# A change to a kernel

A Trainium2 kernel in raw Bass. Each change is traced through the code before it is run; then its result is given, and at the end why.

## The inputs

From the reference program:

~~~python
D_MODEL = 1024
BATCH = 1
SEQ = 1024
DEPTH = 2
CHUNK = 64
N_MIXERS = 2
N_A_LAYERS = (DEPTH + 1) // 2
N_B_LAYERS = DEPTH // 2
RMS_EPS = 1e-6
A_HEAD_DIM = 128
A_HEADS = D_MODEL // A_HEAD_DIM
A_SUB = 16
A_NSUB = CHUNK // A_SUB
B_HEAD_DIM = 64
B_Q_HEADS = D_MODEL // B_HEAD_DIM
B_KV_HEADS = 2
B_GROUP = B_Q_HEADS // B_KV_HEADS
B_KV_WIDTH = B_KV_HEADS * B_HEAD_DIM
WINDOW = 128
WINDOW_CHUNKS = WINDOW // CHUNK
B_IN_WIDTH = D_MODEL + 2 * B_KV_WIDTH + D_MODEL
kernel_name = "hybrid_hgrn2_swa_sink_alibi_sandwich"
_drawn_inputs = setup_inputs
def setup_inputs(seed: int = 0) -> dict:
    key = jax.random.key(seed)
    ks = jax.random.split(key, 12)
    s = D_MODEL ** -0.5
    return {
        "x": jax.random.normal(ks[0], (BATCH, SEQ, D_MODEL), jnp.float32),
        "norm_pre": 1.0 + 0.02 * jax.random.normal(ks[1], (DEPTH, D_MODEL), jnp.float32),
        "norm_post": 1.0 + 0.02 * jax.random.normal(ks[2], (DEPTH, D_MODEL), jnp.float32),
        "a_w_in": s * jax.random.normal(ks[3], (N_A_LAYERS, D_MODEL, 4 * D_MODEL), jnp.float32),
        "a_lb_logits": 0.5 * jax.random.normal(ks[4], (N_A_LAYERS, D_MODEL), jnp.float32),
        "a_norm": 1.0 + 0.02 * jax.random.normal(ks[5], (N_A_LAYERS, D_MODEL), jnp.float32),
        "a_w_out": s * jax.random.normal(ks[6], (N_A_LAYERS, D_MODEL, D_MODEL), jnp.float32),
        "b_w_in": s * jax.random.normal(ks[7], (N_B_LAYERS, D_MODEL, B_IN_WIDTH), jnp.float32),
        "b_sinks": 0.5 * jax.random.normal(ks[8], (N_B_LAYERS, B_Q_HEADS), jnp.float32),
        "b_w_out": s * jax.random.normal(ks[9], (N_B_LAYERS, D_MODEL, D_MODEL), jnp.float32),
    }
def setup_inputs(seed=0):
    import zlib
    import numpy as np
    out = dict(_drawn_inputs(seed))
    spreads = {}
    factors = {'a_norm': 2.851, 'b_sinks': 3.059}
    for name, (base, spread) in spreads.items():
        noise = np.random.default_rng([zlib.crc32(name.encode()), seed]).standard_normal(out[name].shape)
        drawn = base * np.exp(spread * noise) if base else spread * noise
        out[name] = __import__('jax').numpy.asarray(drawn.astype(out[name].dtype))
    for name, factor in factors.items():
        out[name] = (out[name] * factor).astype(out[name].dtype)
    return out
~~~

## The kernel

This version passes the check below. Parts that the changes do not touch are left out, as marked.

~~~python
from collections import namedtuple
import numpy as np
import concourse.bass as bass
from concourse import mybir
F32 = mybir.dt.float32
F32R = mybir.dt.float32r
I32 = mybir.dt.int32
ALU = mybir.AluOpType
ACT = mybir.ActivationFunctionType
AX_X = mybir.AxisListType.X
P = 128
D = 1024
T = 1024
KB = D // P
X_SLOTS = 4
TB = T // P
HALF = 512
# ... lines 18 to 22 left out
HEADS = D // P
A_BLOCKS = 4
A_COLUMN = (D, 0, 3 * D, 2 * D)
DH = 64
KV = 2
NJ = 4
B_KV_BLOCKS = 2
GATE_COLUMN = D + 2 * KV * DH
MASKED = -1.0e30
FIRST_A = 0
# ... lines 33 to 38 stand in the diff
          b_w_out, identity, score_masks, alibi, out, x1_store):
    ds = bass.ds
    at = [(nc.sbuf_base + 31) // 32 * 32]
# ... lines 42 to 67 left out
    split_hi = sb("split_hi", [P, 2, KB, P], F32R)
    split_lo = sb("split_lo", [P, 2, KB, P], F32R)
# ... lines 70 to 83 left out
    woA_hi, woA_lo = z("woA_hi", [P, KB, D], F32R), z("woA_lo", [P, KB, D], F32R)
# ... lines 85 to 117 left out
    hB_hi, hB_lo = z("hB_hi", [P, KB, T], F32R), z("hB_lo", [P, KB, T], F32R)
    z = zoned(zone2)
    woB_hi, woB_lo = z("woB_hi", [P, KB, D], F32R), z("woB_lo", [P, KB, D], F32R)
# ... lines 121 to 127 left out
    ps = nc.alloc_psum_tensor("ps", [P, 8, HALF], F32)
    proj_ps = [ps[:, 0:2, :], ps[:, 2:4, :]]
# ... lines 130 to 132 left out
    names = """
# ... lines 134 to 139 left out
        hi_ready lo_ready odd_lo_ready block_done last_half
        f_abs f_exp f_log f_neg_ready f_neg_exp f_neg_log log_f_ready log_nf_ready k_gate_ready
        log_f_full b_ready silu_q_ready gate_ready val_ready val_turned val_tok_ready
        k_dec_turned k_dec_tok_ready d3_ready e3q_ready e3k_ready q3_ready k3_ready d21_ready e21_ready
        k2_ready k1_ready dq1_ready eq1_ready q1_ready eb_ready dkd_ready ekd_ready decay_ready
# ... lines 145 to 151 stand in the diff
        exped sum_ready inverse_ready probs_ready probs_turned
        probs_t_ready pv_done o_ready
    """.split()
    S = namedtuple("Semaphores", names)(*(nc.alloc_semaphore(n) for n in names))
    raw_loaded = (S.raw_loaded0, S.raw_loaded1)
# ... lines 157 to 164 stand in the diff
    def raw_part(m):
        return w_raw[:, m % 2].rearrange("p a b -> p (a b)").rearrange("p (a b) -> p a b", a=2)
    def first(value):
        return isinstance(value, int) and value == 0
    def row_tile(dram, t):
        return dram[0, ds(t * P, P), :].rearrange("p (k n) -> p k n", k=KB)
    def mixed_tile(t):
        return mixed[:, :, ds(t * P, P)]
# ... lines 173 to 183 left out
    with nc.Block() as block:
        @block.sync
        def _(sp):
            a_cols = a_w_in[0].rearrange("(k p) n -> p k n", p=P)
            b_cols = b_w_in[0].rearrange("(k p) n -> p k n", p=P)
            def load(slot, source, n):
                if not (isinstance(n, int) and n < 2):
                    sp.wait_ge(raw_loaded[slot], 16)
                    sp.wait_ge(S.lo_ready, n - 1)
                sp.dma_start(w_raw[:, slot], source).then_inc(raw_loaded[slot], 16)
            def a_head(h, first_block=0):
                for j in range(first_block, A_BLOCKS):
                    column = h * P + A_COLUMN[j]
# ... lines 197 to 209 stand in the diff
            def load_x(t):
                sp.dma_start(x_in[:, t], x[0, t * P:(t + 1) * P, :]).then_inc(x_in_loaded[t], 16)
            load_x(0)
            sp.dma_start(gain_in[:], gain_row(norm_pre, 0)).then_inc(S.gain_in_loaded, 16)
# ... lines 214 to 216 left out
            load(1, a_cols[:, :, ds(A_COLUMN[1], P)], FIRST_A + 1)
            load_x(3)
# ... lines 219 to 232 stand in the diff
            pool.dma_start(masks[:], score_masks).then_inc(S.const_loaded, 16)
            with nc.allow_non_contiguous_dma("columns of 1024 numbers"):
# ... lines 235 to 238 left out
                for blk in range(2):
                    pool.dma_start(sink[blk * DH:(blk + 1) * DH],
                                   b_sinks[0].rearrange("(j b e) -> b j e", j=NJ, b=2)[blk]
                                   .partition_broadcast(DH)).then_inc(S.const_loaded, 16)
            for t in range(X_SLOTS, TB):
                pool.wait_ge(S.in_scaled, t - X_SLOTS + 1)
                pool.dma_start(x_in[:, t % X_SLOTS], x[0, t * P:(t + 1) * P, :]).then_inc(x_in_loaded[t], 16)
# ... lines 246 to 251 stand in the diff
            def load_resid(source, layer, t, slot):
                pool.wait_ge(S.mix_lo_ready, t + (TB * layer + 1))
                pool.dma_start(mixed_tile(t), row_tile(source, t)).then_inc(resid_loaded[slot], 16)
            def store(target, layer, t, stored):
                pool.wait_ge(S.x1_ready, t + (TB * layer + 1))
                pool.dma_start(row_tile(target, t), mixed_tile(t)).then_inc(stored, 16)
# ... lines 258 to 265 left out
            pool.wait_ge(S.out_tile_done, TB)
# ... lines 267 to 285 left out
            def bands(g):
# ... lines 287 to 296 left out
                cols = slice(g * DH, (g + 1) * DH)
                pool.tensor_copy(v_band[:, 1:NCH:2, :], v_tok[:, :, cols])
# ... lines 299 to 308 stand in the diff
            with pool.Fori(1, TB // 2) as i:
                for slot in range(2):
# ... lines 311 to 316 left out
        def _(pe):
# ... lines 318 to 321 left out
            def three_pass(dst, w_hi, w_lo, v_hi, v_lo, start, stop):
                pe.matmul(dst, w_hi, v_hi, start=start, stop=False)
                pe.matmul(dst, w_lo, v_hi, start=False, stop=False)
                return pe.matmul(dst, w_hi, v_lo, start=False, stop=stop)
            def project(slot, half, h_hi, h_lo, rows=range(KB)):
                toks = slice(half * HALF, (half + 1) * HALF)
                for k in rows:
                    last = three_pass(proj_ps[slot][:, half, :], split_hi[:, slot, k, :], split_lo[:, slot, k, :],
                                      h_hi[:, k, toks], h_lo[:, k, toks], k == 0, k == KB - 1)
                return last
# ... lines 332 to 337 left out
            for j in range(2):
                pe.wait_ge(S.lo_ready, j + 1)
# ... lines 340 to 344 left out
            for j in range(2):
                project(j, 1, hA_hi, hA_lo).then_inc(S.block_done, 1)
            pe.wait_ge(S.ones_set, 1)
            pe.wait_ge(S.zeros_set, 4)
            def turn_values(p):
                pe.wait_ge(S.val_ready, p + 1)
                turn(val, mix_flat[0]).then_inc(S.val_turned, 1)
            def turn_keys(p):
                pe.wait_ge(S.k_dec_ready, p + 1)
                turn(k_dec, mix_flat[1]).then_inc(S.k_dec_turned, 1)
            def level(k, q, dst, done):
# ... lines 356 to 358 left out
                last.then_inc(done, 1)
            def level3(p):
                pe.wait_ge(S.q3_ready, p + 1)
                pe.wait_ge(S.k3_ready, p + 1)
                pe.wait_ge(S.val_tok_ready, p + 1)
                level(k3, q3, mix_flat[0], S.level3_done)
            def updates(p):
                pe.wait_ge(S.val_tok_ready, p + 1)
                pe.wait_ge(S.k_dec_tok_ready, p + 1)
                for r in range(NPAIR - 1):
                    cols = slice(r * P, (r + 1) * P)
                    last = pe.matmul(mix_flat[1][:, cols], k_dec[:, cols], val[:, cols], start=True, stop=True)
                last.then_inc(S.update_done, 1)
            def level2(p):
                pe.wait_ge(S.k2_ready, p + 1)
                pe.wait_ge(S.level3_kept, p + 1)
                level(k2, q3, mix_flat[0], S.level2_done)
            def level1(p):
                pe.wait_ge(S.k1_ready, p + 1)
                pe.wait_ge(S.q1_ready, p + 1)
                pe.wait_ge(S.state_step, p * (NPAIR - 1) + (NPAIR - 1))
                level(k1, q1, mix_flat[1], S.level1_done)
            def level0(p):
                pe.wait_ge(S.k_dec_a_ready, p + 1)
                pe.wait_ge(S.q_dec_b_ready, p + 1)
                pe.wait_ge(S.level2_kept, p + 1)
                for r in range(NPAIR):
                    last = pe.matmul(mix_ps[0][0:CHUNK, 0, r * CHUNK:(r + 1) * CHUNK], k_dec_a[:, r, :],
                                     q_dec_b[:, r, :], start=True, stop=True)
                last.then_inc(S.level0_done, 1)
            def outputs(p):
                pe.wait_ge(S.level1_kept, p + 1)
                pe.wait_ge(S.level0_kept, p + 1)
                pe.wait_ge(S.q_dec_ready, p + 1)
                for r in range(NPAIR):
                    cols = slice(r * P, (r + 1) * P)
                    last = pe.matmul(mix_flat[1][:, cols], val[:, cols], scores[:, r, :], start=True, stop=r == 0)
                    if r:
                        last = pe.matmul(mix_flat[1][:, cols], state[:, r - 1, :], q_dec[:, cols],
                                         start=False, stop=True)
                last.then_inc(S.o_done, 1)
            def means(p):
                pe.wait_ge(S.o_squared, p + 1)
                for half in range(2):
                    last = pe.matmul(mix_ps[0][:, half, :], ones[:], rstd[:, half * HALF:(half + 1) * HALF],
                                     start=True, stop=True)
                last.then_inc(S.mean_done, 1)
            def head_projections(h, between, first_block=0):
                free = ((S.gate_ready, 0), (S.val_ready, 0), (S.log_nf_ready, 1), (S.silu_q_ready, 1))
                for j in range(first_block, A_BLOCKS):
                    pe.wait_ge(S.lo_ready, h * A_BLOCKS + (j + 1))
                    sem, plus = free[j]
                    if plus or not first(h):
                        pe.wait_ge(sem, h + plus)
                    if j == 2:
                        pe.wait_ge(S.f_abs, h + 1)
                    for half in range(2):
                        last = project(j % 2, half, hA_hi, hA_lo)
                        if half == 1:
                            last.then_inc(S.block_done, 1)
                        elif j == A_BLOCKS - 1:
                            last.then_inc(S.last_half, 1)
                        for step in between[2 * j + half]:
                            step(h - 1)
            steps = ((turn_values, turn_keys), (level3, updates), (level2, level1), (level0,), (outputs,),
                     (means,), (), ())
# ... lines 425 to 475 stand in the diff
                    pe.wait_ge(S.q_odd_ready, p * 2 + 2)
                    pe.wait_ge(S.k_band_ready, p + 1)
                else:
                    pe.wait_ge(S.biased, p * 4 + c)
                for n in range(4):
                    for e, q in enumerate((q_even, q_odd)):
                        col = (2 * n + e) * P
                        last = pe.matmul(mix_flat[0][:, col:col + P], q[:, 4 * c + n].rearrange("p b q -> p (b q)"),
                                         k_band[:, 4 * c + n, :],
                                         start=True, stop=True)
                last.then_inc(S.logits_done, 1)
            def turn_probs(p, c):
                pe.wait_ge(S.probs_ready, p * 4 + (c + 1))
                if c:
                    pe.wait_ge(S.o_ready, p * 4 + c)
                src = logits[:, c % 2].rearrange("p n e k -> p (n e k)")
                turn(src, mix_flat[1]).then_inc(S.probs_turned, 1)
            def values_of(p, c):
                pe.wait_ge(S.probs_t_ready, p * 4 + (c + 1))
                if c == 0:
                    pe.wait_ge(S.v_band_ready, p + 1)
                for n in range(4):
                    for e in range(2):
                        last = pe.matmul(mix_ps[1][e * DH:(e + 1) * DH, 0, n * P:(n + 1) * P],
# ... lines 500 to 505 stand in the diff
            L, Tr, V = logits_of, turn_probs, values_of
            attention = ((), attn((L, 0)), (), attn((L, 1)), (), attn((Tr, 0), (L, 2)), attn((V, 0)), (),
                         attn((Tr, 1), (L, 3)), attn((V, 1)), (), attn((Tr, 2)), attn((V, 2)), (), attn((Tr, 3)),
                         attn((V, 3)))
            def step_projections(i, between):
                for j in range(4):
                    pe.wait_ge(S.lo_ready, i * 4 + (FIRST_B + 3 + j))
                    if j < 2:
                        if first(i):
                            pe.wait_ge((S.k_raw_ready, S.v_raw_ready)[j], 1)
                        else:
                            pe.wait_ge(S.q_even_ready, i * 2 + (j - 1))
                            pe.wait_ge(S.q_odd_ready, i * 2 + (j - 1))
                    else:
                        pe.wait_ge(S.gate_ready, i * 2 + (HEADS + j - 1))
                    for quarter in range(4):
                        rows = range(quarter % 2 * (KB // 2), (quarter % 2 + 1) * (KB // 2))
                        last = project(j % 2, quarter // 2, hB_hi, hB_lo, rows)
                        if quarter == 3:
                            last.then_inc(S.block_done, 1)
                        elif quarter == 1 and j == 3:
                            last.then_inc(S.last_half, 1)
                        for step in between[4 * j + quarter]:
                            step(i - 1)
# ... lines 530 to 544 stand in the diff
                nc.scalar.preload_act_table_set("natural_log_exp_and_others")
            def inverse_rms(source, junk, col, squared, logged, ready, n, loaded):
                act.wait_ge(S.cols_set, 2)
                for sem, value in loaded:
                    act.wait_ge(sem, value)
# ... lines 550 to 556 left out
            def split_block(n, slot, free):
                act.wait_ge(raw_loaded[slot], (n - slot) * 8 + 16)
                if free is not None:
                    act.wait_ge(*free)
                nc.scalar.copy(split_hi[:, slot], w_raw[:, slot]).then_inc(S.hi_ready, 1)
            def split_out_weights(layer, m, w_hi):
                n = (FIRST_AO, FIRST_BO)[layer]
                act.wait_ge(raw_loaded[m % 2], (n + m - m % 2) * 8 + 16)
                if m == 0:
                    act.wait_ge(S.last_half, (HEADS, HEADS + NJ)[layer])
                elif m == KB // 2:
                    act.wait_ge(S.block_done, (BLK_B, BLK_END)[layer])
                nc.scalar.copy(out_part(w_hi, m), raw_part(m)).then_inc(S.hi_ready, 1)
# ... lines 570 to 593 left out
            def value_buffer(p):
                act.wait_ge(S.block_done, p * A_BLOCKS + A_BLOCKS)
                nc.scalar.copy(val[:], flat(proj_ps[1])).then_inc(S.val_ready, 1)
            def values_by_token(p):
                act.wait_ge(S.val_turned, p + 1)
                nc.scalar.copy(val[:], mix_flat[0]).then_inc(S.val_tok_ready, 1)
            def keys_by_token(p):
                act.wait_ge(S.k_dec_turned, p + 1)
                nc.scalar.copy(k_dec[:], mix_flat[1]).then_inc(S.k_dec_tok_ready, 1)
# ... lines 603 to 637 left out
            def decays_far(h):
# ... lines 639 to 646 left out
                nc.scalar.activation(tmp1[:, 0:HALF], tmp1[:, 0:HALF], ACT.Exp).then_inc(S.eq1_ready, 1)
                act.wait_ge(S.dkd_ready, h + 1)
                nc.scalar.activation(tmp3[:], tmp3[:], ACT.Exp).then_inc(S.ekd_ready, 1)
            def keep_level0(p):
                act.wait_ge(S.level1_kept, p + 1)
                act.wait_ge(S.level0_done, p + 1)
                nc.scalar.copy(scores[0:CHUNK, :, CHUNK:P],
                               mix_ps[0][0:CHUNK, 0, :].rearrange("p (r c) -> p r c", c=CHUNK))\
                    .then_inc(S.level0_kept, 1)
            def square_output(p):
                act.wait_ge(S.o_done, p + 1)
                nc.scalar.activation(rstd[:], mix_flat[1], ACT.Square).then_inc(S.o_squared, 1)
            def inverse_head_rms(p):
                act.wait_ge(S.mean_done, p + 1)
                nc.scalar.activation(rstd[:], mix_flat[0], ACT.Ln, bias=eps_col[:]).then_inc(S.mean_logged, 1)
                act.wait_ge(S.mean_logged, p + 1)
                nc.scalar.activation(rstd[:], rstd[:], ACT.Exp, scale=-0.5).then_inc(S.rstd_ready, 1)
# ... lines 664 to 689 left out
            head(0, False, True)
            with act.Fori(1, HEADS - 1) as h:
# ... lines 692 to 703 stand in the diff
                nc.scalar.copy(split_hi[:, slot], mixed_tile(t)).then_inc(S.mix_hi_ready, 1)
            def norm_y(layer, t, slot, buffer):
                loaded = [(S.out_tile_done, t + (TB * layer + 1))]
# ... lines 707 to 710 left out
            def high_h(t, slot):
                act.wait_ge(S.h_turned, t + 1)
                nc.scalar.copy(hB_hi[:, :, ds(t * P, P)], mix_flat[slot].rearrange("p (k n) -> p k n", k=KB))\
                    .then_inc(S.h_hi_ready, 1)
# ... lines 715 to 725 stand in the diff
            with act.Fori(1, TB // 2 - 1) as i:
                for slot in range(2):
                    t = i * 2 + slot
                    split_mixed(0, t + 1, 1 - slot, ((S.out_tile_done, t),))
# ... lines 730 to 732 left out
            for t in (TB - 2, TB - 1):
                slot = t % 2
                if t + 1 < TB:
                    split_mixed(0, t + 1, 1 - slot, ((S.out_tile_done, t),))
# ... lines 737 to 746 stand in the diff
            nc.scalar.copy(v_raw[:], flat(proj_ps[1])).then_inc(S.v_raw_ready, 1)
            def next_blk(i, j):
                split_block(i * 4 + (FIRST_B + 2 + j), j % 2, (S.block_done, i * 4 + (BLK_B + j + 1)))
            def gate(i, blk):
                act.wait_ge(S.block_done, i * 4 + (BLK_B + 3 + blk))
                act.wait_ge(S.resid_stored, 16 * TB) if first(i) and blk == 0 else None
                nc.scalar.activation(mixed[:, ds(i * 2 + blk, 1), :].rearrange("p a n -> p (a n)"),
                                     flat(proj_ps[blk]), ACT.Silu).then_inc(S.gate_ready, 1)
            def even_queries(i, blk):
                act.wait_ge(S.zeroB_set, 4)
                act.wait_ge(S.block_done, i * 4 + (BLK_B + 5 + blk))
                if blk == 0 and not first(i):
                    act.wait_ge(S.logits_done, i * 4)
                nc.scalar.activation(q_even[0:DH, :, blk, :], by_chunk(proj_ps[blk])[0:DH], ACT.Copy, scale=DH ** -0.5)\
                    .then_inc(S.q_even_ready, 1)
# ... lines 762 to 777 left out
            def step(i, previous, following):
# ... lines 779 to 796 left out
            def values_by_token_b():
                act.wait_ge(S.v_turned, 1)
                nc.scalar.copy(v_tok[:].rearrange("p t d -> p (t d)"), mix_flat[1]).then_inc(S.v_tok_ready, 1)
            values_by_token_b()
            step(0, False, True)
# ... lines 802 to 823 stand in the diff
            split_mixed(1, 2, 0, ((S.out_tile_done, TB + 1), (S.o_ready, 4 * NJ - 2)))
            probs_by_key(last, 3)
            norm_y(1, 1, 1, y_last)
            split_mixed(1, 3, 1, ((S.out_tile_done, TB + 2),))
            norm_y(1, 2, 0, y_last)
            act.wait_ge(S.o_ready, 4 * NJ)
# ... lines 830 to 836 left out
        def _(dve):
            v = nc.vector
            def split_block(n, slot):
                dve.wait_ge(S.hi_ready, n + 1)
                v.tensor_tensor(split_lo[:, slot], w_raw[:, slot], split_hi[:, slot].bitcast(F32), ALU.subtract)\
                    .then_inc(S.lo_ready, 1)
# ... lines 843 to 849 stand in the diff
            dve.wait_ge(S.keep_ones, 1)
            v.memset(chunks(scan_keep)[:, :, 0:1], 0.0).then_inc(S.keep_set, 1)
# ... lines 852 to 857 left out
            def low_in(t):
                dve.wait_ge(S.in_hi_ready, t + 1)
                cols = slice(t * P, (t + 1) * P)
                v.tensor_tensor(hA_lo[:, :, cols], mix_flat[t % 2].rearrange("p (k n) -> p k n", k=KB),
                                hA_hi[:, :, cols].bitcast(F32), ALU.subtract).then_inc(S.in_lo_ready, 1)
# ... lines 863 to 870 left out
            v.tensor_tensor(lb_tmp[:], lb_tmp[:], lb_tmp[:], ALU.subtract).then_inc(S.bound_shifted, 1)
# ... lines 872 to 876 left out
            v.tensor_tensor(lb_col[:], lb_tmp[:], lb_tmp[:], ALU.subtract).then_inc(S.bound_prob, 1)
# ... lines 878 to 881 left out
            def keep(n, bank, done, kept, p):
# ... lines 883 to 885 left out
                dve.wait_ge(done, p + 1)
# ... lines 887 to 899 left out
            def forget_gate(h):
                f = flat(proj_ps[0])
                dve.wait_ge(S.block_done, h * A_BLOCKS + 1)
# ... lines 903 to 928 left out
            def near_operands(h):
# ... lines 930 to 952 left out
                v.tensor_tensor(chunks(tmp3), b_chunks[:, :, CHUNK - 1:CHUNK].broadcast_to([P, NCH, CHUNK]), b_chunks,
                                ALU.subtract).then_inc(S.dkd_ready, 1)
# ... lines 955 to 981 left out
            def norm_and_gate(p):
# ... lines 983 to 985 left out
                dve.wait_ge(S.gate_ready, p + 1)
                row = mixed[:, ds(p, 1), :].rearrange("p a n -> p (a n)")
                v.scalar_tensor_tensor(row, rstd[:], gn_col[:, ds(p, 1)], row, ALU.mult, ALU.mult)\
                    .then_inc(S.mixed_ready, 1)
            def head(h, previous, following):
# ... lines 991 to 1006 left out
                if following:
                    split_block(n + 4, 0)
                far_operands(h)
            head(0, False, True)
            with dve.Fori(1, HEADS - 1) as h:
# ... lines 1012 to 1029 stand in the diff
                    .then_inc(S.mix_lo_ready, 1)
            def add_y(layer, t, slot, buffer, gain):
                n = t + (TB * layer + 1)
                dve.wait_ge(S.y_rms, n)
                v.scalar_tensor_tensor(buffer[:, slot], flat(proj_ps[slot]), rms[:, slot:slot + 1], gain[:],
                                       ALU.mult, ALU.mult).then_inc(S.y_scaled, 1)
                dve.wait_ge(S.y_scaled, n)
                dve.wait_ge(resid_loaded[slot], (t - slot) * 8 + (64 * layer + 16))
                v.tensor_tensor(mixed_tile(t), buffer[:, slot].rearrange("p (k n) -> p k n", k=KB), mixed_tile(t),
                                ALU.add).then_inc(S.x1_ready, 1)
            def low_h(t, slot):
                dve.wait_ge(S.h_hi_ready, t + 1)
                cols = ds(t * P, P)
                v.tensor_tensor(hB_lo[:, :, cols], mix_flat[slot].rearrange("p (k n) -> p k n", k=KB),
                                hB_hi[:, :, cols].bitcast(F32), ALU.subtract).then_inc(S.h_lo_ready, 1)
            def scale_h(t, slot):
                dve.wait_ge(S.x1_rms, t + 1)
# ... lines 1047 to 1058 stand in the diff
            with dve.Fori(1, TB // 2 - 1) as i:
                for slot in range(2):
                    t = i * 2 + slot
                    split_mixed(0, t + 1, 1 - slot)
# ... lines 1063 to 1065 left out
            for t in (TB - 2, TB - 1):
                slot = t % 2
                if t + 1 < TB:
                    split_mixed(0, t + 1, 1 - slot)
# ... lines 1070 to 1079 stand in the diff
            dve.wait_ge(S.sinks_negated, 1)
            def odd_queries(i, blk):
                dve.wait_ge(S.zeroB_set, 4)
                dve.wait_ge(S.block_done, i * 4 + (BLK_B + 5 + blk))
                if blk == 0 and not first(i):
                    dve.wait_ge(S.logits_done, i * 4)
                v.tensor_scalar(q_odd[DH:P, :, blk, :], by_chunk(proj_ps[blk])[DH:P], DH ** -0.5, None, ALU.mult)\
                    .then_inc(S.q_odd_ready, 1)
            def shift(p, c):
# ... lines 1089 to 1101 left out
                rows = neg_max[:, buf].rearrange("p (n e) -> p n e", e=2)
                neg_sinks = sink[:, ds(p, 1), :].broadcast_to([P, 4, 2])
                v.scalar_tensor_tensor(rows, rows, -1.0, neg_sinks, ALU.mult, ALU.min).then_inc(S.max_ready, 1)
# ... lines 1105 to 1117 left out
            def gate_output(p, c):
                dve.wait_ge(S.pv_done, p * 4 + (c + 1))
                dve.wait_ge(S.gate_ready, p * 2 + (HEADS + 2))
# ... lines 1121 to 1125 left out
                last.then_inc(S.o_ready, 1)
            M, N, G = shift, normalise, gate_output
            def step(i, previous, following):
# ... lines 1129 to 1138 left out
                if following:
                    split_block(n + 4, 0)
                odd_queries(i, 0)
                attend((G, 3))
            step(0, False, True)
# ... lines 1144 to 1166 stand in the diff
            gate_output(last, 2)
            dve.wait_ge(S.gain_last_loaded, 16)
            add_y(1, 0, 0, y_last, gain_last)
            split_mixed(1, 2, 0)
# ... lines 1171 to 1195 left out
        for half in range(2):
# ... lines 1197 to 1218 left out
~~~

## The check

Each version is built for the chip and then run in the instruction-level simulator with its race detector on. The run must end, and the outputs must be finite and agree with the reference within bounds. A version can fail by a data race, a semaphore race, a deadlock, NaN or inf, wrong values, a read of memory that it has not written, or a refusal by the build. The simulator fills memory that was never written with NaN and refuses most reads of bytes that still belong to an earlier tile.

## Change 1, to the kernel above

~~~diff
--- before.py
+++ after.py
@@ -33,6 +33,7 @@
 FIRST_AO = FIRST_A + A_BLOCKS * HEADS
 FIRST_B = FIRST_AO + KB
 FIRST_BO = FIRST_B + B_KV_BLOCKS + 4 * NJ
+EARLY = (HEADS - 1, 2 * (NJ - 1))
 BLK_B = A_BLOCKS * HEADS
 BLK_END = BLK_B + B_KV_BLOCKS + 4 * NJ
 def build(nc, x, norm_pre, norm_post, a_w_in, a_lb_logits, a_norm, a_w_out, b_w_in, b_sinks,
@@ -145,7 +146,7 @@
         pair_decay_ready q_dec_b_ready q_dec_ready k_dec_a_ready k_dec_ready
         level3_done level2_done level1_done level0_done level3_kept level2_kept level1_kept level0_kept
         update_done state_step o_done o_squared mean_done mean_logged rstd_ready o_scaled mixed_ready
-        mix_hi_ready mix_lo_ready out_tile_done y_squared y_logged y_rms y_scaled x1_ready
+        early_hi_ready early_lo_ready mix_hi_ready mix_lo_ready out_tile_done y_squared y_logged y_rms y_scaled x1_ready
         x1_squared x1_logged x1_rms h_scaled h_turned h_hi_ready h_lo_ready
         k_raw_ready v_raw_ready v_turned v_tok_ready zeroB_set q_even_ready q_odd_ready
         k_band_ready v_swap_ready v_band_ready sinks_negated logits_done biased edge_masked max_part max_ready sink_shifted
@@ -157,8 +158,9 @@
     x_in_loaded = (S.x_in_loaded0, S.x_in_loaded1, S.x_in_loaded2, S.x_in_loaded3, S.x_in_loaded4, S.x_in_loaded5,
                    S.x_in_loaded6, S.x_in_loaded7)
     resid_loaded = (S.resid_loaded0, S.resid_loaded1)
-    def low_b(m):
-        return (S.odd_lo_ready, m // 2 + 1) if m % 2 else (S.lo_ready, FIRST_BO + m // 2 + 1)
+    def low_part(layer, m):
+        first_weight = (FIRST_AO, FIRST_BO)[layer]
+        return (S.odd_lo_ready, 4 * layer + m // 2 + 1) if m % 2 else (S.lo_ready, first_weight + m + 2)
     def out_part(w, m):
         half, k = m // 4, m % 4 * 2
         return w[:, k:k + 2, half * HALF:(half + 1) * HALF]
@@ -197,13 +199,14 @@
                     if not first(h):
                         column = sp.snap(column)
                     load(j % 2, a_cols[:, :, ds(column, P)], h * A_BLOCKS + (FIRST_A + j))
-            def out_weights(w, n, split):
+            def out_weights(layer, w):
+                n = (FIRST_AO, FIRST_BO)[layer]
                 for m in range(KB):
                     half, k = m // 4, m % 4 * 2
                     if m < 2:
                         sp.wait_ge(S.lo_ready, n + m - 1)
                     else:
-                        sp.wait_ge(*split(m - 2))
+                        sp.wait_ge(*low_part(layer, m - 2))
                     sp.dma_start(raw_part(m),
                                  w[0, k * P:(k + 2) * P, half * HALF:(half + 1) * HALF]
                                  .rearrange("(a p) n -> p a n", p=P)).then_inc(raw_loaded[m % 2], 16)
@@ -219,14 +222,15 @@
             a_head(0, 2)
             with sp.Fori(1, HEADS) as h:
                 a_head(h)
-            out_weights(a_w_out, FIRST_AO, lambda m: (S.lo_ready, FIRST_AO + m + 1))
+            out_weights(0, a_w_out)
             load(0, b_cols[:, :, D:D + P], FIRST_B)
+            sp.wait_ge(*low_part(0, KB - 1))
             load(1, b_cols[:, :, D + P:D + 2 * P], FIRST_B + 1)
             with sp.Fori(1, NJ + 1) as i:
                 for j in range(4):
                     column = i * 2 * P + ((GATE_COLUMN if j < 2 else 0) + (j % 2) * P - 2 * P)
                     load(j % 2, b_cols[:, :, ds(column, P)], i * 4 + (FIRST_B - 2 + j))
-            out_weights(b_w_out, FIRST_BO, low_b)
+            out_weights(1, b_w_out)
         @block.gpsimd
         def _(pool):
             pool.dma_start(ident[:], identity).then_inc(S.ident_loaded, 16)
@@ -246,6 +250,12 @@
             pool.memset(ones[:], 1.0 / P).then_inc(S.ones_set, 1)
             for t in (k1, k2, q1, scores):
                 pool.memset(t[:], 0.0).then_inc(S.zeros_set, 1)
+            def low_weights(layer, w_hi, w_lo):
+                for m in range(1, KB, 2):
+                    pool.wait_ge(S.hi_ready, (FIRST_AO, FIRST_BO)[layer] + m + 1)
+                    pool.tensor_tensor(out_part(w_lo, m), raw_part(m), out_part(w_hi, m).bitcast(F32), ALU.subtract)\
+                        .then_inc(S.odd_lo_ready, 1)
+            low_weights(0, woA_hi, woA_lo)
             pool.wait_ge(S.mixed_ready, HEADS)
             pool.dma_start(gain_post[:], gain_row(norm_post, 0)).then_inc(S.gains_loaded, 16)
             pool.dma_start(gain_pre[:], gain_row(norm_pre, 1)).then_inc(S.gains_loaded, 16)
@@ -299,10 +309,7 @@
                 pool.tensor_copy(v_band[:, 0:NCH:2, :], v_swap[:, :, cols]).then_inc(S.v_band_ready, 2)
             for g in range(KV):
                 bands(g)
-            for m in range(1, KB, 2):
-                pool.wait_ge(S.hi_ready, FIRST_BO + m + 1)
-                pool.tensor_tensor(out_part(woB_lo, m), raw_part(m), out_part(woB_hi, m).bitcast(F32), ALU.subtract)\
-                    .then_inc(S.odd_lo_ready, 1)
+            low_weights(1, woB_hi, woB_lo)
             pool.wait_ge(S.resid_stored, 16 * TB)
             for slot in range(2):
                 load_resid(x1_store, 1, slot, slot)
@@ -425,51 +432,78 @@
             head_projections(0, ((),) * 8, 2)
             with pe.Fori(1, HEADS) as h:
                 head_projections(h, steps)
-            for group in steps:
-                for step in group:
-                    step(HEADS - 1)
-            def out_tile(layer, t, slot, weights, free, between=((), ())):
+            last_head = HEADS - 1
+            def early(t, half, *rows):
+                early_rows(0, t, half, range(*rows))
+            def out_rows(layer, slot, half, rows):
+                w_hi, w_lo = ((woA_hi, woA_lo), (woB_hi, woB_lo))[layer]
+                cols = slice(half * HALF, (half + 1) * HALF)
+                for k in rows:
+                    last = three_pass(proj_ps[slot][:, half, :], split_hi[:, slot, k, :], split_lo[:, slot, k, :],
+                                      w_hi[:, k, cols], w_lo[:, k, cols], k == 0, k == KB - 1)
+                return last
+            def early_rows(layer, t, half, rows):
+                if rows[0] == 0 and half == 0:
+                    pe.wait_ge(S.early_lo_ready, 2 * layer + t + 1)
+                    banks = (((S.gate_ready, HEADS),), ((S.val_ready, HEADS),),
+                             ((S.q_even_ready, 2 * NJ - 1), (S.q_odd_ready, 2 * NJ - 1)),
+                             ((S.q_even_ready, 2 * NJ), (S.q_odd_ready, 2 * NJ)))[2 * layer + t]
+                    for sem, value in banks:
+                        pe.wait_ge(sem, value)
+                for k in rows:
+                    if t == 0 and k % 2 == 0:
+                        pe.wait_ge(*low_part(layer, half * 4 + k // 2))
+                    out_rows(layer, t, half, range(k, k + 1))
+            def out_tile(layer, t, slot):
                 pe.wait_ge(S.mix_lo_ready, t + (TB * layer + 1))
-                for sem, value in free:
-                    pe.wait_ge(sem, value)
-                w_hi, w_lo = weights
+                pe.wait_ge(S.y_scaled, t + (TB * layer - 1))
                 for half in range(2):
-                    cols = slice(half * HALF, (half + 1) * HALF)
-                    for k in range(KB):
-                        if first(t) and k % 2 == 0:
-                            m = half * 4 + k // 2
-                            pe.wait_ge(*(low_b(m) if layer else (S.lo_ready, FIRST_AO + m + 1)))
-                        last = three_pass(proj_ps[slot][:, half, :], split_hi[:, slot, k, :], split_lo[:, slot, k, :],
-                                          w_hi[:, k, cols], w_lo[:, k, cols], k == 0, k == KB - 1)
-                    if half:
-                        last.then_inc(S.out_tile_done, 1)
-                    for step in between[half]:
-                        step(NJ - 1)
+                    last = out_rows(layer, slot, half, range(KB))
+                last.then_inc(S.out_tile_done, 1)
             def turn_h(t, slot):
                 pe.wait_ge(S.h_scaled, t + 1)
                 turn(y_norm[:, slot], mix_flat[slot]).then_inc(S.h_turned, 1)
-            woA, woB = (woA_hi, woA_lo), (woB_hi, woB_lo)
-            out_tile(0, 0, 0, woA, ((S.gate_ready, HEADS),))
-            out_tile(0, 1, 1, woA, ((S.val_ready, HEADS),))
+            turn_values(last_head)
+            turn_keys(last_head)
+            early(0, 0, 0, 3)
+            level3(last_head)
+            updates(last_head)
+            early(0, 0, 3, EARLY[0])
+            level2(last_head)
+            early(0, 1, 0, 3)
+            level1(last_head)
+            early(0, 1, 3, EARLY[0])
+            level0(last_head)
+            early(1, 0, 0, 3)
+            outputs(last_head)
+            early(1, 0, 3, 5)
+            means(last_head)
+            early(1, 0, 5, EARLY[0])
+            early(1, 1, 0, 4)
+            pe.wait_ge(S.mix_lo_ready, 1)
+            for half in range(2):
+                last = out_rows(0, 0, half, range(EARLY[0], KB))
+            last.then_inc(S.out_tile_done, 1)
+            pe.wait_ge(S.mix_lo_ready, 2)
+            out_rows(0, 1, 0, range(EARLY[0], KB))
+            out_rows(0, 1, 1, range(4, KB)).then_inc(S.out_tile_done, 1)
             turn_h(0, 0)
             with pe.Fori(1, TB // 2) as i:
-                out_tile(0, i * 2, 0, woA, ((S.y_scaled, i * 2 - 1),))
+                out_tile(0, i * 2, 0)
                 turn_h(i * 2 - 1, 1)
-                out_tile(0, i * 2 + 1, 1, woA, ((S.y_scaled, i * 2),))
+                out_tile(0, i * 2 + 1, 1)
                 turn_h(i * 2, 0)
             pe.wait_ge(S.lo_ready, FIRST_B + 1)
             pe.wait_ge(S.y_scaled, TB - 1)
             pe.wait_ge(S.h_lo_ready, TB // 2)
             project(0, 0, hB_hi, hB_lo)
+            pe.wait_ge(S.lo_ready, FIRST_B + 2)
+            pe.wait_ge(S.y_scaled, TB)
+            project(1, 0, hB_hi, hB_lo)
             turn_h(TB - 1, 1)
             pe.wait_ge(S.h_lo_ready, TB)
-            project(0, 1, hB_hi, hB_lo).then_inc(S.block_done, 1)
-            pe.wait_ge(S.lo_ready, FIRST_B + 2)
-            pe.wait_ge(S.y_scaled, TB)
-            for half in range(2):
-                last = project(1, half, hB_hi, hB_lo)
-            last.then_inc(S.block_done, 1)
-            pe.wait_ge(S.v_raw_ready, 1)
+            for slot in range(2):
+                project(slot, 1, hB_hi, hB_lo).then_inc(S.block_done, 1)
             def logits_of(p, c):
                 if c == 0:
                     pe.wait_ge(S.q_even_ready, p * 2 + 2)
@@ -500,6 +534,7 @@
                                          v_band[:, 4 * c + n, :], probs_t[:, n, e, :], start=True, stop=True)
                 last.then_inc(S.pv_done, 1)
             def turn_v(p):
+                pe.wait_ge(S.v_raw_ready, 1)
                 turn(v_raw, mix_flat[1]).then_inc(S.v_turned, 1)
             def attn(*steps):
                 return tuple((lambda p, f=f, c=c: f(p, c)) for f, c in steps)
@@ -530,15 +565,32 @@
             step_projections(0, ((turn_v,),) + ((),) * 15)
             with pe.Fori(1, NJ) as i:
                 step_projections(i, attention)
-            for step in attn((L, 0), (L, 1), (Tr, 0), (L, 2), (V, 0), (Tr, 1), (L, 3), (V, 1)):
-                step(NJ - 1)
-            out_tile(1, 0, 0, woB, ((S.q_even_ready, 2 * NJ - 1), (S.q_odd_ready, 2 * NJ - 1)),
-                     (attn((Tr, 2)), attn((V, 2))))
-            out_tile(1, 1, 1, woB, ((S.q_even_ready, 2 * NJ), (S.q_odd_ready, 2 * NJ)),
-                     (attn((Tr, 3)), attn((V, 3))))
+            p = NJ - 1
+            logits_of(p, 0)
+            logits_of(p, 1)
+            early_rows(1, 0, 0, range(EARLY[1]))
+            turn_probs(p, 0)
+            logits_of(p, 2)
+            early_rows(1, 0, 1, range(EARLY[1]))
+            values_of(p, 0)
+            turn_probs(p, 1)
+            logits_of(p, 3)
+            early_rows(1, 1, 0, range(EARLY[1]))
+            values_of(p, 1)
+            turn_probs(p, 2)
+            pe.wait_ge(S.mix_lo_ready, TB + 1)
+            for half in range(2):
+                last = out_rows(1, 0, half, range(EARLY[1], KB))
+            last.then_inc(S.out_tile_done, 1)
+            values_of(p, 2)
+            pe.wait_ge(S.mix_lo_ready, TB + 2)
+            out_rows(1, 1, 0, range(EARLY[1], KB))
+            turn_probs(p, 3)
+            out_rows(1, 1, 1, range(KB)).then_inc(S.out_tile_done, 1)
+            values_of(p, 3)
             with pe.Fori(1, TB // 2) as i:
-                out_tile(1, i * 2, 0, woB, ((S.y_scaled, i * 2 + (TB - 1)),))
-                out_tile(1, i * 2 + 1, 1, woB, ((S.y_scaled, i * 2 + TB),))
+                out_tile(1, i * 2, 0)
+                out_tile(1, i * 2 + 1, 1)
         @block.scalar
         def _(act):
             def exp_and_log():
@@ -692,12 +744,32 @@
                 head(h, True, True)
             head(HEADS - 1, True, False)
             last = HEADS - 1
+            def weights_a(*ms):
+                for m in ms:
+                    split_out_weights(0, m, woA_hi)
+            def split_early(layer, t, free):
+                for sem, value in free:
+                    act.wait_ge(sem, value)
+                rows = slice(0, EARLY[layer])
+                nc.scalar.copy(split_hi[:, t, rows], mixed_tile(t)[:, rows]).then_inc(S.early_hi_ready, 1)
+            def split_late(layer, t, done):
+                act.wait_ge(*done)
+                rows = slice(EARLY[layer], KB)
+                nc.scalar.copy(split_hi[:, t, rows], mixed_tile(t)[:, rows]).then_inc(S.mix_hi_ready, 1)
+            weights_a(0, 1)
+            split_early(0, 0, ((S.mixed_ready, HEADS - 1), (S.block_done, BLK_B - 1)))
+            weights_a(2)
             value_buffer(last)
-            for k, step in enumerate((values_by_token, keys_by_token, None, None, keep_level0, square_output,
-                                      inverse_head_rms, None)):
-                split_out_weights(0, k, woA_hi)
-                if step:
-                    step(last)
+            weights_a(3)
+            values_by_token(last)
+            keys_by_token(last)
+            weights_a(4)
+            split_early(0, 1, ((S.block_done, BLK_B),))
+            weights_a(5, 6)
+            keep_level0(last)
+            weights_a(7)
+            square_output(last)
+            inverse_head_rms(last)
             def split_mixed(layer, t, slot, free):
                 for sem, value in free:
                     act.wait_ge(sem, value)
@@ -715,11 +787,11 @@
             def norm_x1(t, slot):
                 inverse_rms(mixed_tile(t), y_norm[:, slot].rearrange("p (k n) -> p k n", k=KB), 2 + slot,
                             S.x1_squared, S.x1_logged, S.x1_rms, t + 1, [(S.x1_ready, t + 1)])
-            split_mixed(0, 0, 0, ((S.mixed_ready, HEADS),))
-            split_mixed(0, 1, 1, ())
+            split_late(0, 0, (S.mixed_ready, HEADS))
+            split_late(0, 1, (S.mixed_ready, HEADS))
             norm_y(0, 0, 0, y_norm)
+            split_mixed(0, 2, 0, ((S.out_tile_done, 1),))
             norm_x1(0, 0)
-            split_mixed(0, 2, 0, ((S.out_tile_done, 1),))
             norm_y(0, 1, 1, y_norm)
             high_h(0, 0)
             norm_x1(1, 1)
@@ -737,10 +809,11 @@
                 else:
                     split_block(FIRST_B, 0, (S.out_tile_done, TB - 1))
                 norm_y(0, t, slot, y_norm)
+                if t == TB - 1:
+                    split_block(FIRST_B + 1, 1, (S.out_tile_done, TB))
                 high_h(t - 1, 1 - slot)
                 norm_x1(t, slot)
             high_h(TB - 1, 1)
-            split_block(FIRST_B + 1, 1, (S.out_tile_done, TB))
             split_block(FIRST_B + 2, 0, (S.block_done, BLK_B + 1))
             nc.scalar.copy(k_raw[:], flat(proj_ps[0])).then_inc(S.k_raw_ready, 1)
             split_block(FIRST_B + 3, 1, (S.block_done, BLK_B + 2))
@@ -802,22 +875,25 @@
             with act.Fori(1, NJ - 1) as i:
                 step(i, True, True)
             step(NJ - 1, True, False)
-            even_queries(NJ - 1, 1)
             last = NJ - 1
-            def weights(*ms):
+            def weights_b(*ms):
                 for m in ms:
                     split_out_weights(1, m, woB_hi)
-            weights(0, 1)
+            weights_b(0, 1)
+            split_early(1, 0, ((S.o_ready, 4 * (NJ - 1)), (S.block_done, BLK_END - 1)))
+            weights_b(2)
+            even_queries(last, 1)
             exp_logits(last, 0)
-            weights(2, 3)
+            weights_b(3)
             exp_logits(last, 1)
             probs_by_key(last, 0)
+            weights_b(4, 5, 6)
+            split_early(1, 1, ((S.block_done, BLK_END),))
             exp_logits(last, 2)
-            weights(4, 5)
             probs_by_key(last, 1)
-            split_mixed(1, 0, 0, ((S.o_ready, 4 * NJ - 3),))
-            weights(6, 7)
-            split_mixed(1, 1, 1, ())
+            split_late(1, 0, (S.o_ready, 4 * NJ - 3))
+            split_late(1, 1, (S.o_ready, 4 * NJ - 3))
+            weights_b(7)
             exp_logits(last, 3)
             probs_by_key(last, 2)
             norm_y(1, 0, 0, y_last)
@@ -843,7 +919,7 @@
             def split_out_weights(layer, m, w_hi, w_lo):
                 dve.wait_ge(S.hi_ready, (FIRST_AO, FIRST_BO)[layer] + m + 1)
                 v.tensor_tensor(out_part(w_lo, m), raw_part(m), out_part(w_hi, m).bitcast(F32), ALU.subtract)\
-                    .then_inc(S.lo_ready, 1)
+                    .then_inc(S.lo_ready, 2)
             v.memset(eps_col[:], EPS).then_inc(S.cols_set, 1)
             v.memset(one_col[:], 1.0).then_inc(S.cols_set, 1)
             v.memset(scan_keep[:], 1.0).then_inc(S.keep_ones, 1)
@@ -1012,18 +1088,29 @@
                 head(h, True, True)
             head(HEADS - 1, True, False)
             last = HEADS - 1
-            for k in range(2):
-                split_out_weights(0, k, woA_hi, woA_lo)
+            def split_early(layer, t):
+                dve.wait_ge(S.early_hi_ready, 2 * layer + t + 1)
+                rows = slice(0, EARLY[layer])
+                v.tensor_tensor(split_lo[:, t, rows], mixed_tile(t)[:, rows], split_hi[:, t, rows].bitcast(F32),
+                                ALU.subtract).then_inc(S.early_lo_ready, 1)
+            def split_late(layer, t):
+                dve.wait_ge(S.mix_hi_ready, TB * layer + t + 1)
+                rows = slice(EARLY[layer], KB)
+                v.tensor_tensor(split_lo[:, t, rows], mixed_tile(t)[:, rows], split_hi[:, t, rows].bitcast(F32),
+                                ALU.subtract).then_inc(S.mix_lo_ready, 1)
+            def weights_a(m):
+                split_out_weights(0, m, woA_hi, woA_lo)
+            weights_a(0)
+            split_early(0, 0)
+            weights_a(2)
             keep(0, 0, S.level3_done, S.level3_kept, last)
             states(last)
             keep(1, 0, S.level2_done, S.level2_kept, last)
-            for k in range(2, 5):
-                split_out_weights(0, k, woA_hi, woA_lo)
+            weights_a(4)
+            weights_a(6)
             keep(2, 1, S.level1_done, S.level1_kept, last)
-            for k in range(5, 7):
-                split_out_weights(0, k, woA_hi, woA_lo)
+            split_early(0, 1)
             norm_and_gate(last)
-            split_out_weights(0, 7, woA_hi, woA_lo)
             def split_mixed(layer, t, slot):
                 dve.wait_ge(S.mix_hi_ready, t + (TB * layer + 1))
                 v.tensor_tensor(split_lo[:, slot], mixed_tile(t), split_hi[:, slot].bitcast(F32), ALU.subtract)\
@@ -1047,12 +1134,12 @@
                 v.scalar_tensor_tensor(y_norm[:, slot].rearrange("p (k n) -> p k n", k=KB), mixed_tile(t),
                                        rms[:, 2 + slot:3 + slot], gain_pre[:].rearrange("p (k n) -> p k n", k=KB),
                                        ALU.mult, ALU.mult).then_inc(S.h_scaled, 1)
-            split_mixed(0, 0, 0)
-            split_mixed(0, 1, 1)
+            split_late(0, 0)
+            split_late(0, 1)
             dve.wait_ge(S.gains_loaded, 32)
             add_y(0, 0, 0, y_norm, gain_post)
+            split_mixed(0, 2, 0)
             scale_h(0, 0)
-            split_mixed(0, 2, 0)
             add_y(0, 1, 1, y_norm, gain_post)
             low_h(0, 0)
             scale_h(1, 1)
@@ -1070,10 +1157,11 @@
                 else:
                     split_block(FIRST_B, 0)
                 add_y(0, t, slot, y_norm, gain_post)
+                if t == TB - 1:
+                    split_block(FIRST_B + 1, 1)
                 low_h(t - 1, 1 - slot)
                 scale_h(t, slot)
             low_h(TB - 1, 1)
-            split_block(FIRST_B + 1, 1)
             split_block(FIRST_B + 2, 0)
             split_block(FIRST_B + 3, 1)
             dve.wait_ge(S.bias_loaded, 16)
@@ -1144,23 +1232,25 @@
             with dve.Fori(1, NJ - 1) as i:
                 step(i, True, True)
             step(NJ - 1, True, False)
-            odd_queries(NJ - 1, 1)
             last = NJ - 1
-            def weights(m):
+            def weights_b(m):
                 split_out_weights(1, m, woB_hi, woB_lo)
-            weights(0)
+            weights_b(0)
+            odd_queries(last, 1)
+            split_early(1, 0)
+            weights_b(2)
             shift(last, 0)
-            weights(2)
             shift(last, 1)
             normalise(last, 0)
+            weights_b(4)
+            weights_b(6)
+            split_early(1, 1)
             shift(last, 2)
             normalise(last, 1)
             gate_output(last, 0)
-            weights(4)
+            split_late(1, 0)
+            split_late(1, 1)
             gate_output(last, 1)
-            split_mixed(1, 0, 0)
-            weights(6)
-            split_mixed(1, 1, 1)
             shift(last, 3)
             normalise(last, 2)
             normalise(last, 3)
~~~

### Trace

1. The diff, in order.
- Constants: `EARLY = (7, 6)`. Semaphores `early_hi_ready` and `early_lo_ready` are added.
- `low_b` becomes `low_part(layer, m)`: odd m waits `odd_lo_ready >= 4*layer + m//2 + 1`, even m waits `lo_ready >= first_weight + m + 2`.
- SP: `out_weights` takes the layer. One wait on `low_part(0, 7)` is added before `load(1, ...)` of FIRST_B + 1.
- Pool: `low_weights` makes the odd lo parts for both layers. Layer 0 sits before the wait on `mixed_ready`.
- PE, layer 0: the plain tail steps are replaced by steps interleaved with `early` rows in `proj_ps[0]` and `proj_ps[1]`. `project` of FIRST_B and FIRST_B + 1 is reordered, and the `v_raw_ready` wait moves into `turn_v`.
- PE, layer 1: the same pattern with 6 early rows.
- ACT: `weights_a`, `split_early` and `split_late` are interleaved with the last head. The `split_mixed(0, 2, 0)`, FIRST_B + 1 and layer 1 sequences move.
- DVE: even weights only, with `lo_ready` raised by 2. Early and late splits are added.

2. Do the semaphore counts still add up? FIRST_AO = 4 * 8 = 32, so `lo_ready` is 32 before the out weights. DVE handles m = 0, 2, 4, 6, giving 34, 36, 38, 40. `low_part(0, 0)` wants 34 and `low_part(0, 6)` wants 40. FIRST_B = 40, so later block numbers keep their meaning. `odd_lo_ready` goes 1 to 4 in layer 0 and 5 to 8 in layer 1, matching `4 * layer + m // 2 + 1`. The counts agree.

3. Is a raw slot reused too early? SP loads m = 2 after `low_part(0, 0)`, m = 3 after `low_part(0, 1)`, and so on to m = 7 after `low_part(0, 5)`. FIRST_B into slot 0 waits `lo_ready >= 39`, which only the step to 40 (m = 6) meets. FIRST_B + 1 into slot 1 has the added `sp.wait_ge(*low_part(0, KB - 1))`, so Pool's read of m = 7 is over. Each lo reader follows `hi_ready`, so ACT's read is over too.

4. May Pool write `woA_lo` this early? Pool waits `hi_ready >= 32 + m + 1`. ACT raised it after `last_half >= 8` for m < 4, or after `block_done >= BLK_B` (32) for m >= 4. These are the waits that ordered DVE's writes before, so Pool inherits them. Its operands are all in SBUF, which GpSimd may access.

5. Does the first early split read finished data? `split_early(0, 0, ((S.mixed_ready, HEADS - 1), (S.block_done, BLK_B - 1)))` copies rows 0 to 6 of tile 0. `mixed_ready >= 7` covers heads 0 to 6. `block_done >= 31` covers block j = 2 of head 7, the last reader of split slot 0. DVE writes the lo half after `early_hi_ready >= 1`. `split_early(0, 1)` waits `block_done >= 32` for slot 1. Both are ordered.

6. Are the open accumulation groups safe in PSUM? `early` half 0 writes bank 0 (tile 0) or bank 2 (tile 1) with start at k = 0, and half 1 writes bank 1 or bank 3. The level matmuls go to `mix_flat` and `mix_ps`, while the early rows stay inside `proj_ps`. The allocation of the mix banks is left out, but `proj_ps` has banks 0 to 3 for itself in the passing kernel's concurrent use. `gate_ready >= 8` frees slot 0. No start flag lands in an open group's bank here.

7. Now the progress of the layer 0 tail, from the point where PE has finished head 7's projections. `level0_done` is 7, since the loop runs `step(h - 1)` for h = 1 to 7, that is heads 0 to 6.
- PE: `turn_values(7)` and `turn_keys(7)` wait for ACT's `value_buffer` and DVE's far operands. ACT before `value_buffer` has weights 0, 1, 2 and one early split, none needing PE beyond block 32.
- PE: `early(0, 0, 0, 3)` needs `early_lo_ready` 1, `lo_ready` 34 and `odd_lo_ready` 1. ACT's m = 0, 1 and early split, DVE's m = 0 and early split, and Pool's m = 1 supply them.
- PE: `level3` and `updates` need `val_tok_ready` and `k_dec_tok_ready`. ACT gives them after weight 3, whose load needs only `odd_lo_ready` 1.
- PE: `early(0, 0, 3, 7)` waits at k = 4 for `lo_ready` 36 (DVE m = 2) and at k = 6 for `odd_lo_ready` 2 (Pool m = 3). Both come.
- PE: `level2` waits `level3_kept`, and DVE has reached `keep(0, ...)`.

8. `early(0, 1, 0, 3)`: the arguments are t = 0, half = 1, rows 0 to 2. At k = 0 it waits `low_part(0, 4)`, `lo_ready` 38. DVE gets there after `keep(1, ..., S.level2_done, ...)`, and `level2` is already issued. At k = 2 it waits `low_part(0, 5)`, `odd_lo_ready` 3. ACT reaches weight 5 after `keys_by_token`, weight 4 and `split_early(0, 1)`. This passes. `level1` then needs `state_step`, which `states(last)` gives.

9. `early(0, 1, 3, EARLY[0])`: t = 0, half = 1, rows 3, 4, 5, 6. At k = 4 it waits `low_part(0, 6)`, `lo_ready` 40; ACT `weights_a(5, 6)` and DVE `weights_a(6)` supply it. At k = 6 the line `pe.wait_ge(*low_part(layer, half * 4 + k // 2))` gives m = 4 + 3 = 7, which is `odd_lo_ready >= 4`. Who brings the fourth increment?
- Pool, at m = 7, after `hi_ready >= 32 + 8 = 40`.
- ACT has done m = 0 to 6, so `hi_ready` is 39. Its printed order is `weights_a(5, 6)`, `keep_level0(last)`, `weights_a(7)`.
- `keep_level0(7)` waits `S.level1_kept >= 8` and `S.level0_done >= 8`.
- `level0_done` becomes 8 only in PE's `level0(last)`, which stands after `early(0, 1, 3, EARLY[0])` in PE's program.

10. Can anything break this cycle? `level1_kept` arrives, since DVE's `keep(2, ...)` needs `level1_done`, and `level1` was issued earlier. That leaves ACT on `level0_done`, still 7. `hi_ready` is raised only by ACT's block and out-weight copies, and `odd_lo_ready` only by Pool's `low_weights`. Waits on an engine's queue hold the instructions behind them: ACT's queue is strict FIFO, and PE's matmuls stay in program order. The reorder window pulls only LDWEIGHTS ahead, which the Trainium skill page on TensorE states, so `level0` cannot overtake. The cycle is PE (k = 6) -> Pool (m = 7) -> ACT (`weights_a(7)`) -> `keep_level0` -> PE (`level0`). It closes with no timing assumption.

11. Is the layer 1 tail the same? EARLY[1] = 6 stops at k = 5, so half 1 asks at most for `low_part(1, 6)`. ACT does `weights_b(4, 5, 6)` after `probs_by_key(last, 0)`, whose turn PE issues before half 1. Weight 7 is needed first for the late row of tile 0, after `mix_lo_ready`, and ACT's `weights_b(7)` before `exp_logits(last, 3)` needs nothing later from PE. That tail does not show the cycle, but execution does not reach it.

12. The moved `v_raw_ready` wait and the swapped `split_mixed(0, 2, 0)` also lie after the stop point. Nothing printed before it shows an unordered access: steps 3 to 6 close the slots, zones and banks. The certain event is PE stuck on `odd_lo_ready >= 4` at 3, ACT on `level0_done >= 8` at 7 and Pool on `hi_ready >= 40` at 39. The forecast is a deadlock in the last head of layer 0, on every schedule.

Verdict before the run: it deadlocks (chance of passing: 3 in 100).

### Result

The version deadlocked.

~~~text
DeadlockException: Deadlock detected!
simulate(): machine quiescent with 20 timeline(s) still parked — deadlock:
  core 0 I-1197: parked on SemWait { wait: SyncWait { sync_type: semaphore, id: 141, ant_name: Some("odd_lo_ready"), wait_mode: sem_ge_imm, wait_value: Some(4), wait_reg: None }, receive_overhead_ns: 29 }
  core 0 I-198: parked on SemWait { wait: SyncWait { sync_type: semaphore, id: 141, ant_name: Some("odd_lo_ready"), wait_mode: sem_ge_imm, wait_value: Some(4), wait_reg: None }, receive_overhead_ns: 0 }
  core 0 I-2780: parked on SemWait { wait: SyncWait { sync_type: semaphore, id: 186, ant_name: Some("level0_done"), wait_mode: sem_ge_imm, wait_value: Some(8), wait_reg: None }, receive_overhead_ns: 8 }
[cut]
~~~

## Trying a fix

Steps 9 and 10 found it: `odd_lo_ready` 4 is PE's and SP's wait, `level0_done` 8 ACT's; the message is cut. Weight 7 must precede `keep_level0`. Layer 1's late rows read weight 7's low part without a wait, so they need `low_part(1, KB - 1)`.

~~~diff
--- before.py
+++ after.py
@@ -580,4 +580,5 @@
             turn_probs(p, 2)
             pe.wait_ge(S.mix_lo_ready, TB + 1)
+            pe.wait_ge(*low_part(1, KB - 1))
             for half in range(2):
                 last = out_rows(1, 0, half, range(EARLY[1], KB))
@@ -766,7 +767,6 @@
             weights_a(4)
             split_early(0, 1, ((S.block_done, BLK_B),))
-            weights_a(5, 6)
+            weights_a(5, 6, 7)
             keep_level0(last)
-            weights_a(7)
             square_output(last)
             inverse_head_rms(last)
~~~

Weight 7's load needs `odd_lo_ready` 3, which weight 5 brings, so `hi_ready` reaches 40 without `level0`. In layer 1 the new wait for 8 is met: ACT reaches `weights_b(7)` after `split_late`, which needs only `o_ready` 13. No count changes. The remaining risk is a race in the layer tails that the deadlock hid, chiefly in left-out lines. Chance of passing: 85 in 100.

The patched version passed the check.

The run confirms that the patched version ends with agreeing outputs; it was not run on a chip. The patch cures the cycle; no run tested the layer 1 wait alone. `keep_level0` now stands behind weight 7's copy. The new wait also holds half 0, which needs only part 3; before half 1 would do. "Weight 7 must precede `keep_level0`" is too strong: PE's k = 6 row of half 1 could instead move behind `level0(last_head)`.

## Why change 1 failed

The deciding rule is that a wait must not stand ahead, on an in-order queue, of the step that its producers wait for. It follows from the code's waits plus program order: the Trainium skill page on TensorE says that ScalarE is strict FIFO and that PE's matmuls stay in order. A chip following these waits would hang too; not run.

Before the change, all of the last head's steps stood ahead of `out_tile`, so no wait of PE for an out-weight part stood ahead of `level0`.

The second rule is that each read of a weight part needs a wait that covers its writer. The old `out_tile` had one for every pair of rows of tile 0. In layer 1 the change left rows 6 and 7 of half 1 with `mix_lo_ready` alone, which says nothing of Pool's write of part 7. The deadlock came before any run could show this.

The trace in hindsight. The forecast was right, by the right cause. Step 9 decided it and step 10 closed the cycle. Step 7 is false in "whose load needs only `odd_lo_ready` 1": SP must first pass `lo_ready` >= 34 for m = 2. Step 11 is false in "the late row of tile 0": `range(EARLY[1], KB)` is rows 6 and 7. It also passed over that PE waits there only for `mix_lo_ready`, not for `odd_lo_ready` 8, while ACT and Pool handle m = 7 after `split_late`. That is a race on the `woB` parts by the printed lines, though no run showed it; the patched version's wait on `low_part(1, KB - 1)` closes it. Step 10's claim about `keep` rests partly on left-out lines. The first result settles the layer 0 cycle only.

To carry over. When partial accumulation work is moved ahead of other steps on an in-order queue, list every wait that each moved range brings with it, and follow the producers' queues for a wait on a step now placed behind that range. Check also that rows left for later still have a weight wait that covers them.
